# A change to a kernel

A Trainium2 kernel in raw Bass. Each change is traced through the code before it is run; then its result is given, and at the end why.

## The inputs

From the reference program:

~~~python
D_MODEL = 1024
BATCH = 1
SEQ = 1024
DEPTH = 2
GRID_W = 64
CTX_LEN = 256
HEAD_DIM = 64
BRANCH_W = D_MODEL // 2
MIX_W = 2 * BRANCH_W
NA_HEADS = BRANCH_W // HEAD_DIM
NA_WIN_ROWS = 8
NA_WIN_COLS = 16
GQA_HEADS = BRANCH_W // HEAD_DIM
GQA_KV_HEADS = 2
GQA_GROUP = GQA_HEADS // GQA_KV_HEADS
GQA_KV_W = GQA_KV_HEADS * HEAD_DIM
ROPE_THETA = 10000.0
ROPE_FREQS = HEAD_DIM // 4
Q_BLOCK = 128
RWKV_HEADS = BRANCH_W // HEAD_DIM
DECAY_LORA = 32
ICLR_LORA = 32
HY_WIDTH = BRANCH_W
HY_ORDER = 2
HY_POS_BANDS = 16
HY_POS_DIM = 1 + 2 * HY_POS_BANDS
HY_FILTER_HIDDEN = 64
HY_DECAY_TARGET = 1e-2
HY_FAST_DECAY_PCT = 0.3
HY_SLOW_DECAY_PCT = 1.5
NORM_EPS = 1e-6
RWKV_GN_EPS = 64e-5
N_ATTN_LAYERS = (DEPTH + 1) // 2
N_REC_LAYERS = DEPTH // 2
ATTN_SPLITS = (BRANCH_W, BRANCH_W, BRANCH_W, BRANCH_W, BRANCH_W, GQA_KV_W, GQA_KV_W, BRANCH_W)
ATTN_IN = 6 * BRANCH_W + 2 * GQA_KV_W
RWKV_SHIFT_W = 3 * BRANCH_W + 2 * DECAY_LORA + 2 * ICLR_LORA
DEPTH_2 = 1
CHUNK = 128
def setup_inputs(seed=0):
    out = dict(first_inputs(seed))
    for name, value in second_inputs(seed + 1).items():
        if name != "x":
            out[name + "_2"] = value
    return out
def setup_inputs(seed=0):
    import zlib
    import numpy as np
    out = dict(_drawn_inputs(seed))
    spreads = {}
    factors = {'gqa_q_gain': 6.051,
     'gqa_k_gain': 5.809,
     'rwkv_w_up': 3.58,
     'rwkv_gn_w': 4.69,
     'rwkv_gn_b': 3.771}
    for name, (base, spread) in spreads.items():
        noise = np.random.default_rng([zlib.crc32(name.encode()), seed]).standard_normal(out[name].shape)
        drawn = base * np.exp(spread * noise) if base else spread * noise
        out[name] = jnp.asarray(drawn.astype(out[name].dtype))
    for name, factor in factors.items():
        out[name] = (out[name] * factor).astype(out[name].dtype)
    return out
~~~

## The kernel

This version passes the check below. Parts that the changes do not touch are left out, as marked.

~~~python
from contextlib import ExitStack
import numpy as np
import concourse.bass as bass
from concourse import mybir
F32 = mybir.dt.float32
ACT = mybir.ActivationFunctionType
ALU = mybir.AluOpType
AX = mybir.AxisListType
P = 128
D = 1024
KT = D // P
LAT = 1024
CTX = 256
TOK = LAT + CTX
LT = LAT // P
CT = CTX // P
HD = 64
HEADS = 8
HW = HEADS * HD
# ... lines 20 to 31 left out
class Stage:
    def __init__(self, nc, name):
        self.nc, self.name, self.stack, self.sems, self.n = nc, name, ExitStack(), [], 0
    def __enter__(self):
        return self
    def sb(self, name, shape, dt=F32, side="left"):
        return self.stack.enter_context(self.nc.sbuf_tensor(f"{self.name}_{name}", shape, dt, side=side))
    def ps(self, name, shape=(P, 512), dt=F32):
        return self.stack.enter_context(self.nc.psum_tensor(f"{self.name}_{name}", list(shape), dt))
# ... lines 41 to 119 left out
def norm_stage(nc, name, ident, tiles, xT, x_of, y_of=None, gate=None, y_row=None, z_row=None, z_out=None,
               modA=None, modB=None):
# ... lines 122 to 131 left out
        loaded = [st.sem(f"loaded{p}") for p in range(2)]
        row_in = st.sem("row_in")
        z_ready, ss_ready, ms_ready, rt_ready, xn_ready, trans, evac, stored, dve_seq, zz = (st.sem(n) for n in (
            "z_ready", "ss_ready", "ms_ready", "rt_ready", "xn_ready", "trans", "evac", "stored", "dve_seq", "zz"))
# ... lines 136 to 236 left out
        stored = [st.sem(f"stored{r}") for r in range(R)]
# ... lines 238 to 306 left out
        loaded = [st.sem(f"loaded{p}") for p in range(2)]
        gains_in, ss_ready, ms_ready, rt_ready, roped, trans, evac_a, evac_v, stored, dve_seq = (st.sem(n) for n in (
            "gains_in", "ss_ready", "ms_ready", "rt_ready", "roped", "trans", "evac_a", "evac_v", "stored", "dve_seq"))
# ... lines 310 to 392 left out
def attention_stage(nc, name, ident, loops, K, nk, units, loads, NLOAD, kv_shared, o_out, window=None, causal=None):
# ... lines 394 to 420 left out
        loaded = [st.sem(f"loaded{s}") for s in range(2)]
        scored, maxed, probs, trans, turned, summed, normed, stored, dve_seq, bias_ready = (st.sem(n) for n in (
            "scored", "maxed", "probs", "trans", "turned", "summed", "normed", "stored", "dve_seq", "bias_ready"))
# ... lines 424 to 426 left out
            tl = units[x]["tiles"]
# ... lines 428 to 494 left out
                                mm = pe.matmul(po[w % 2][:, 0:HD], probT[w % 2][:, t, :], v[ks][:, u["tiles"][t], :],
                                               start=(t == 0), stop=(t == len(u["tiles"]) - 1))
# ... lines 497 to 566 left out
        zeroed, filled, stored = (st.sem(n) for n in ("zeroed", "filled", "stored"))
# ... lines 568 to 649 left out
        loaded = [st.sem(f"loaded{p}") for p in range(2)]
# ... lines 651 to 690 left out
NF = 9
C = 64
NCH = TOK // C
CCH = CTX // C
# ... lines 695 to 697 left out
        zeroed, stored = st.sem("zeroed"), st.sem("stored")
# ... lines 699 to 708 left out
def rwkv_feature_stage(nc, ap, ident, U2, FE, segments):
    with Stage(nc, "feat") as st:
# ... lines 711 to 746 left out
        for tiles, row0, out0 in segments:
            with nc.Fori(0, tiles) as i:
                with nc.Block() as block:
                    @block.sync
                    def _(sp):
                        for a in range(3):
# ... lines 753 to 761 stand in the diff
                        nc.scalar.activation(lora[:, 0:64], s[:, 1536:1600], ACT.Tanh)
                        nc.scalar.copy(lora[:, 64:128], s[:, 1600:1664]).then_inc(tanh, 1)
                        act.wait_ge(trans, 1)
                        nc.scalar.copy(loraT[:, :], pt[:, 0:P]).then_inc(turned, 1)
                        nc.scalar.copy(f[:, 0, :], s[:, 0:512])
# ... lines 767 to 774 left out
                    def _(pe):
                        pe.wait_ge(tanh, 1)
                        pe.transpose(pt[:, 0:P], lora[:, :], ident[:, :]).then_inc(trans, 1)
                        pe.wait_ge(turned, 1)
# ... lines 779 to 782 left out
                    def _(dve):
# ... lines 784 to 804 left out
                        for d in range(2):
                            dve.tensor_scalar(f[:, 3 + 3 * d, :], z[:, d, :], -float(np.exp(-0.5)), None, ALU.mult)
                            link(dve.tensor_tensor(f[:, 5 + 3 * d, :], f[:, 2, :], z[:, 2 + d, :], ALU.mult))
                            link(dve.scalar_tensor_tensor(out=z[:, 2 + d, :], in0=z[:, 2 + d, :], scalar=-1.0, in1=ka_row[:, :], op0=ALU.add, op1=ALU.mult))
                            link(dve.scalar_tensor_tensor(out=f[:, 4 + 3 * d, :], in0=z[:, 2 + d, :], scalar=1.0, in1=k, op0=ALU.add, op1=ALU.mult))
# ... lines 810 to 844 stand in the diff
                sp.dma_start(tri[:, :, :], ap["tri"]).then_inc(const_in, 16)
                sp.dma_start(lev[:, :, :, :], ap["lev"]).then_inc(const_in, 16)
                sp.dma_start(lev0[:, :, :], ap["lev0"]).then_inc(const_in, 16)
                sp.dma_start(keep[:, :, :, :], ap["keep"]).then_inc(const_in, 16)
                sp.wait_ge(const_in, 64)
            @block.vector
            def _(dve):
# ... lines 852 to 1061 stand in the diff
        lev[:, 0, n] = same & (s // b < t // b)
        lev[:, 1, n] = same & (s // b > t // b)
    lev0 = -np.stack([lev[:, 0, 0].T, lev[:, 1, 0].T], 1)
    return tri, keep, lev, np.ascontiguousarray(lev0)
# ... lines 1066 to 1069 left out
def hyena_conv3_stage(nc, ap, U2, HX):
    W3 = 3 * HW
    with Stage(nc, "conv3") as st:
# ... lines 1073 to 1075 left out
        const_in, stored = st.sem("const_in"), st.sem("stored")
        loaded = [st.sem(f"loaded{p}") for p in range(2)]
        done = [st.sem(f"done{p}") for p in range(2)]
        seq = [st.sem(f"seq{p}") for p in range(2)]
# ... lines 1080 to 1115 left out
def hyena_stage(nc, ap, HX, O):
    with Stage(nc, "hy") as st:
        z = st.sb("z", [P, LT, HW])
        with Stage(nc, "hyp") as sr:
# ... lines 1120 to 1124 left out
            KS = st.sb("KS", [P, 2, 8, HW])
            YS = st.sb("YS", [P, 2, 8, HW])
# ... lines 1127 to 1130 left out
def hyena_filters(nc, ap, HX, z, plus, minus, rk, Kn):
    TWO_PI_HI, TWO_PI_LO = 6.28125, float(2 * np.pi - 6.28125)
    MAGIC = 12582912.0
    with Stage(nc, "hyf") as sf:
# ... lines 1135 to 1145 left out
        ones = sf.sb("ones", [P, P])
# ... lines 1147 to 1151 left out
        small_in, set_, hid_mm, reduced, sine, taps_mm, taps_out, squared, sums, root, seq, z_in, nyq = (sf.sem(n) for n in names)
# ... lines 1153 to 1262 left out
        bank = [ss.ps(f"bank{i}") for i in range(6)]
        f_in = [ss.sem(f"f_in{b}") for b in range(2)]
        k_mm, k_out, z_mm, z_out, seq = (ss.sem(n) for n in ("k_mm", "k_out", "z_mm", "z_out", "seq"))
# ... lines 1266 to 1358 left out
def hyena_inverse(nc, ap, order, HX, YS, z, O):
    with Stage(nc, f"inv{order}") as st:
# ... lines 1361 to 1367 left out
        mm_done, out, stored, seq = (st.sem(n) for n in ("mm_done", "out", "stored", "seq"))
# ... lines 1369 to 1373 left out
        with nc.Fori(0, LT // 2) as m:
            with nc.Block() as block:
# ... lines 1376 to 1393 left out
                def _(dve):
                    link = Linked(dve, seq)
                    for b in range(2):
# ... lines 1397 to 1402 left out
                        dve.tensor_tensor(zt if O is None else tb, tb, x[b][:, :].unsqueeze(1), ALU.mult).then_inc(out, 1)
# ... lines 1404 to 1426 left out
def rwkv_readout_stage(nc, ap, FE, Y, O):
    GN_EPS = 64e-5
    with Stage(nc, "read") as st:
# ... lines 1430 to 1434 left out
        const_in, ms_ready, rt_ready, centred, squared, done, stored = (st.sem(n) for n in (
            "const_in", "ms_ready", "rt_ready", "centred", "squared", "done", "stored"))
        loaded = [st.sem(f"loaded{p}") for p in range(2)]
        bonus_in = [st.sem(f"bonus_in{p}") for p in range(2)]
        seq, pseq = st.sem("seq"), st.sem("pseq")
# ... lines 1440 to 1445 left out
                sp.wait_ge(const_in, 48)
        with nc.Fori(0, LT // 2) as i:
# ... lines 1448 to 1460 stand in the diff
                    sp.wait_ge(stored, 32)
                @block.scalar
# ... lines 1463 to 1468 left out
                def heads(x):
                    return x.rearrange("p (h d) -> p h d", d=HD)
                @block.gpsimd
                def _(pool):
# ... lines 1473 to 1479 stand in the diff
                        link(pool.tensor_scalar(f[p][:, 2, :], f[p][:, 2, :], 0.5, None, ALU.mult))
                @block.vector
# ... lines 1482 to 1488 stand in the diff
                        link(dve.tensor_scalar(m[p][:, 0, :], m[p][:, 0, :], 1.0 / HD, None, ALU.mult))
                        dve.tensor_tensor(heads(yy), heads(yy), m[p][:, 0, :].unsqueeze(2).to_broadcast([P, HEADS, HD]), ALU.subtract).then_inc(centred, 1)
                        dve.wait_ge(pseq, 4 * p + 4)
                        link(dve.tensor_reduce(m[p][:, 2, :], heads(f[p][:, 2, :]), AX.X, ALU.add))
                        link(dve.tensor_tensor(heads(f[p][:, 1, :]), heads(f[p][:, 1, :]), m[p][:, 2, :].unsqueeze(2).to_broadcast([P, HEADS, HD]), ALU.mult))
# ... lines 1494 to 1503 left out
def forget_stage(nc, ap, U3, keep):
    with Stage(nc, "forget") as st:
# ... lines 1506 to 1508 left out
        tri = st.sb("tri", [P, P])
        ones = st.sb("ones", [P, P])
        pc = st.ps("pc")
        loaded, x_ready, exped, lns, lf, mm_done, seq = (st.sem(n) for n in ("loaded", "x_ready", "exped", "lns", "lf", "mm_done", "seq"))
        with nc.Block() as block:
            @block.sync
            def _(sp):
                sp.dma_start(f[:, :, :], U3[:, 2560:2568].rearrange("(n p) h -> p n h", p=P)).then_inc(loaded, 16)
                sp.dma_start(b[:, :], ap["b_forget_2"][0].partition_broadcast(P)).then_inc(loaded, 16)
                sp.dma_start(tri[:, :], ap["tri128"]).then_inc(loaded, 16)
            @block.scalar
            def _(act):
                act.wait_ge(x_ready, 1)
                nc.scalar.activation(g[:, :, :], g[:, :, :], ACT.Exp).then_inc(exped, 1)
# ... lines 1523 to 1525 left out
            def _(dve):
# ... lines 1527 to 1534 left out
                dve.tensor_tensor(f[:, :, :], f[:, :, :], g[:, :, :], ALU.subtract).then_inc(lf, 1)
# ... lines 1536 to 1538 left out
            def _(pe):
                pe.wait_ge(lf, 1)
                pe.wait_ge(loaded, 48)
                pe.wait_ge(seq, 1)
# ... lines 1543 to 1553 left out
        loaded = [st.sem(f"loaded{p}") for p in range(2)]
        filled = [st.sem(f"filled{p}") for p in range(2)]
        trans, evac, stored = (st.sem(n) for n in ("trans", "evac", "stored"))
# ... lines 1557 to 1625 left out
        tri = st.sb("tri", [P, P])
# ... lines 1627 to 1630 left out
        const_in, trans, gelu, centred, squared, ms_ready, rt_ready, v_ready, mixed, done, stored, seq = (st.sem(n) for n in (
            "const_in", "trans", "gelu", "centred", "squared", "ms_ready", "rt_ready", "v_ready", "mixed", "done", "stored", "seq"))
        loaded = [st.sem(f"loaded{p}") for p in range(2)]
# ... lines 1634 to 1707 left out
def merge_stage(nc, ident, O, xT, gain):
    with Stage(nc, "merge") as st:
# ... lines 1710 to 1714 left out
        loaded = [st.sem(f"loaded{p}") for p in range(2)]
        ss_ready, ms_ready, rt_ready, scaled, trans, evac, seq = (st.sem(n) for n in ("ss_ready", "ms_ready", "rt_ready", "scaled", "trans", "evac", "seq"))
        with nc.Fori(0, LT // 2) as i:
            with nc.Block() as block:
# ... lines 1719 to 1749 left out
                def _(pe):
                    for n in range(4):
                        pe.wait_ge(scaled, n + 1)
# ... lines 1753 to 1816 left out
def build(nc, ap, out, scratch, part="ab"):
    U1 = scratch("U1", (TOK, ATTN_IN))
    QT = scratch("QT", (13 * P, TOK))
    REP = scratch("REP", (HEADS, PADR, HD, P))
    O1 = scratch("O1", (TOK, D))
# ... lines 1822 to 1828 stand in the diff
    Y2 = scratch("Y2", (LAT, D))
    H0 = scratch("H0", (LAT, D))
    U3 = scratch("U3", (LAT, BLK_IN))
    QF = scratch("QF", (2 * HEADS, KF, LAT))
    O3 = scratch("O3", (LAT, D))
# ... lines 1834 to 1840 left out
    with Stage(nc, "main") as st:
        ident = st.sb("ident", [P, P])
# ... lines 1843 to 1845 left out
        with nc.Block() as block:
            @block.sync
            def _(sp):
                sp.dma_start(ident[:, :], ap["ident"]).then_inc(const_in, 16)
                for g, (src, lo, hi) in enumerate((("pre_mix_gain_2", 0, 8), ("pre_ffn_gain_2", 0, 8), ("out_norm_a_gain_2", 0, 4), ("out_norm_b_gain_2", 4, 8))):
                    to = {0: 0, 1: 2, 2: 1, 3: 1}[g]
                    sp.dma_start(gains[:, to, lo:hi], cols(ap[src][0]), allow_slow_non_contiguous=True).then_inc(const_in, 16)
# ... lines 1853 to 1911 left out
def constants():
    tri, keep, lev, lev0 = scan_constants()
    feats, window, dft, idft, alt = hyena_constants()
    s, t = np.meshgrid(np.arange(P), np.arange(P), indexing="ij")
    return dict(ident=np.eye(P, dtype=np.float32), rope=rope_table(), window_mask=window_mask(), tri=tri, keep=keep, lev=lev, lev0=lev0,
                hy_feats=feats, hy_window=window, dft=dft, idft=idft, alternate=alt,
                tri128=(s <= t).astype(np.float32),
                causal_mask=np.where(s >= t, 0.0, -1e30).astype(np.float32))
# ... lines 1920 to 1940 left out
~~~

## The check

Each version is built for the chip and then run in the instruction-level simulator with its race detector on. The run must end, and the outputs must be finite and agree with the reference within bounds. A version can fail by a data race, a semaphore race, a deadlock, NaN or inf, wrong values, a read of memory that it has not written, or a refusal by the build. The simulator fills memory that was never written with NaN and refuses most reads of bytes that still belong to an earlier tile.

## Change 1, to the kernel above

~~~diff
--- before.py
+++ after.py
@@ -753,9 +753,11 @@
                             src = U2[row0 + a - 1:row0 + a - 1 + tiles * P, 0:RW].rearrange("(n p) d -> n p d", p=P)
                             sp.dma_start(u[a][:, :], src[i]).then_inc(loaded, 16)
                         sp.wait_ge(done, 1)
-                        dst = FE[out0:out0 + tiles * P, :, :].rearrange("(n p) f d -> n p f d", p=P)
-                        sp.dma_start(dst[i], f[:, :, :]).then_inc(stored, 16)
-                        sp.wait_ge(stored, 16)
+                        dst = FE[out0:out0 + tiles * P].rearrange("(n p) b (x d) -> n p b x d", p=P, d=HD)
+                        heads = f[:, :, :].rearrange("p f (a b d) -> p b (f a) d", b=2, d=HD)
+                        for b in range(2):
+                            sp.dma_start(dst[i][:, b], heads[:, b]).then_inc(stored, 16)
+                        sp.wait_ge(stored, 32)
                     @block.scalar
                     def _(act):
                         act.wait_ge(shifted, 1)
@@ -810,35 +812,38 @@
                         dve.sem_inc(done, 1)
                 st.clear()
 def rwkv_scan_stage(nc, ap, ident, FE, Y):
-    W = HEADS * C
+    NP2 = HEADS // 2
+    W = NP2 * P
     LEV = 6
     with Stage(nc, "scan") as st:
-        tri = st.sb("tri", [C, 4, C])
-        lev = st.sb("lev", [C, 2, LEV, C])
-        lev0 = st.sb("lev0", [C, 2, C])
-        keep = st.sb("keep", [C, 2, 2, C])
-        ones = st.sb("ones", [C, 1])
-        S = [st.sb(f"S{d}", [C, W]) for d in range(2)]
-        F = [st.sb(f"F{d}", [C, 6, W]) for d in range(2)]
-        ex = [st.sb(f"ex{d}", [C, 3, W]) for d in range(2)]
-        eT = [st.sb(f"eT{d}", [C, HEADS]) for d in range(2)]
-        q4 = [st.sb(f"q4{d}", [C, 4, W]) for d in range(2)]
-        AR = [st.sb(f"AR{d}", [C, HEADS, 2, C]) for d in range(2)]
-        KB = [st.sb(f"KB{d}", [C, 2, W]) for d in range(2)]
-        GB = [st.sb(f"GB{d}", [C, HEADS, 2, C]) for d in range(2)]
-        GK = [st.sb(f"GK{d}", [C, HEADS, 2, C]) for d in range(2)]
-        X = [st.sb(f"X{d}", [C, LEV, W]) for d in range(2)]
-        T = [st.sb(f"T{d}", [C, W]) for d in range(2)]
-        TT = [st.sb(f"TT{d}", [C, W]) for d in range(2)]
-        Pm = [st.sb(f"Pm{d}", [C, W]) for d in range(2)]
-        Wm = [st.sb(f"Wm{d}", [C, W]) for d in range(2)]
-        Un = [st.sb(f"Un{d}", [C, W]) for d in range(2)]
-        Yo = [st.sb(f"Yo{d}", [C, W]) for d in range(2)]
-        bank = [[st.ps(f"bank{d}{b}", (C, 512)) for b in range(4)] for d in range(2)]
+        tri = st.sb("tri", [P, 4, P])
+        lev = st.sb("lev", [P, 2, LEV, P])
+        lev0 = st.sb("lev0", [P, 2, P])
+        keep = st.sb("keep", [P, 2, 2, P])
+        ones = st.sb("ones", [P, P])
+        S = [st.sb(f"S{d}", [P, W]) for d in range(2)]
+        F = [[st.sb(f"F{d}{c}", [P, 6, NP2, C]) for c in range(2)] for d in range(2)]
+        ex = [st.sb(f"ex{d}", [P, 3, NP2, C]) for d in range(2)]
+        eT = [st.sb(f"eT{d}", [P, W]) for d in range(2)]
+        LW = [st.sb(f"LW{d}", [P, NP2, P]) for d in range(2)]
+        V = [st.sb(f"V{d}", [P, NP2, P]) for d in range(2)]
+        q4 = [st.sb(f"q4{d}", [P, 4, NP2, P]) for d in range(2)]
+        AR = [st.sb(f"AR{d}", [P, NP2, 2, P]) for d in range(2)]
+        KB = [st.sb(f"KB{d}", [P, 2, W]) for d in range(2)]
+        GB = [st.sb(f"GB{d}", [P, NP2, 2, P]) for d in range(2)]
+        GK = [st.sb(f"GK{d}", [P, NP2, 2, P]) for d in range(2)]
+        X = [st.sb(f"X{d}", [P, LEV, W]) for d in range(2)]
+        T = [st.sb(f"T{d}", [P, W]) for d in range(2)]
+        TT = [st.sb(f"TT{d}", [P, W]) for d in range(2)]
+        Pm = [st.sb(f"Pm{d}", [P, W]) for d in range(2)]
+        Wm = [st.sb(f"Wm{d}", [P, W]) for d in range(2)]
+        Un = [st.sb(f"Un{d}", [P, W]) for d in range(2)]
+        Yo = [st.sb(f"Yo{d}", [P, NP2, P]) for d in range(2)]
+        bank = [[st.ps(f"bank{d}{b}") for b in range(4)] for d in range(2)]
         const_in, cleared = st.sem("const_in"), st.sem("cleared")
         e = [{n: st.sem(f"{n}{d}") for n in (
-            "loaded", "sums", "exps", "scaled", "turned", "turned_a", "turned_v", "grams", "masked", "levels", "mb", "t0",
-            "p_mm", "p_out", "dt_mm", "dt_out", "w_mm", "w_out", "u_mm", "u_out", "ys_mm", "y_out", "stored", "seq")} for d in range(2)]
+            "loaded", "blocks", "sums", "exps", "scaled", "turned", "turned_a", "turned_v", "grams", "masked", "levels", "mb", "t0",
+            "p_mm", "p_out", "dt_mm", "dt_out", "w_mm", "w_out", "u_mm", "u_out", "ys_mm", "y_out", "s_out", "stored", "seq")} for d in range(2)]
         with nc.Block() as block:
             @block.sync
             def _(sp):
@@ -852,210 +857,242 @@
                 dve.memset(ones[:, :], 1.0).then_inc(cleared, 1)
                 for d in range(2):
                     dve.memset(S[d][:, :], 0.0).then_inc(cleared, 1)
-                dve.wait_ge(cleared, 3)
+                    dve.memset(LW[d][:, :, :], 0.0).then_inc(cleared, 1)
+                    dve.memset(V[d][:, :, :], 0.0).then_inc(cleared, 1)
+                    dve.memset(q4[d][:, :, :, :], 0.0).then_inc(cleared, 1)
+                dve.wait_ge(cleared, 9)
         st.clear()
-        FEv = FE.rearrange("(n c) f d -> n c f d", c=C)
-        def hc(h):
-            return slice(h * C, (h + 1) * C)
-        def chunk(i, nb, emit):
-            at = (i, nb)
+        FEv = FE.rearrange("(n c) b f -> n c b f", c=C)
+        def hp(h):
+            return slice(h * P, (h + 1) * P)
+        HALF = [slice(0, C), slice(C, P)]
+        def chunks(at, emit):
             with nc.Block() as block:
                 @block.sync
                 def _(sp):
-                    for d in range(2):
-                        sp.dma_start(F[d][:, 0:3, :], FEv[at[d]][:, 0:3, :]).then_inc(e[d]["loaded"], 16)
-                        sp.dma_start(F[d][:, 3:6, :], FEv[at[d]][:, 3 + 3 * d:6 + 3 * d, :]).then_inc(e[d]["loaded"], 16)
+                    for c in range(2):
+                        for d in range(2):
+                            for b in range(2):
+                                sp.dma_start(F[d][c][HALF[b], 0:3, :, :], FEv[at(d, c)][:, b, 0:3 * 256]).then_inc(e[d]["loaded"], 16)
+                                sp.dma_start(F[d][c][HALF[b], 3:6, :, :], FEv[at(d, c)][:, b, (3 + 3 * d) * 256:(6 + 3 * d) * 256]).then_inc(e[d]["loaded"], 16)
                     if emit:
-                        for d in range(2):
-                            sp.wait_ge(e[d]["y_out"], 1)
-                            yv = Y[d].rearrange("(n c) w -> n c w", c=C)
-                            sp.dma_start(yv[at[d] - CCH], Yo[d][:, :]).then_inc(e[d]["stored"], 16)
-                        for d in range(2):
-                            sp.wait_ge(e[d]["stored"], 16)
+                        for c in range(2):
+                            for d in range(2):
+                                sp.wait_ge(e[d]["y_out"], c + 1)
+                                yv = Y[d].rearrange("(n c) (a b w) -> n b c a w", c=C, b=2, w=HD)
+                                for b in range(2):
+                                    sp.dma_start(yv[at(d, c) - CCH, b], Yo[d][HALF[b], :, HALF[b]]).then_inc(e[d]["stored"], 16)
+                        for d in range(2):
+                            sp.wait_ge(e[d]["stored"], 64)
                 @block.tensor
                 def _(pe):
-                    for d in range(2):
-                        s, b = e[d], bank[d]
-                        pe.wait_ge(s["loaded"], 32)
-                        pe.matmul(b[0][:, :], tri[:, 2 * d, :], F[d][:, 3, :], start=True, stop=True)
-                        pe.matmul(b[1][:, :], tri[:, 2 * d + 1, :], F[d][:, 3, :], start=True, stop=True)
-                        for h in range(HEADS):
-                            mm = pe.matmul(b[2][:, h:h + 1], F[d][:, 3, hc(h)], ones[:, :], start=True, stop=True)
-                        mm.then_inc(s["sums"], 1)
-                    for d in range(2):
-                        s, b = e[d], bank[d]
-                        for x, to in ((0, 3), (1, 0), (2, 1), (3, 2)):
-                            pe.wait_ge(s["scaled"], x + 1)
-                            if x == 1:
-                                pe.wait_ge(s["exps"], 4)
-                            for h in range(HEADS):
-                                mm = pe.transpose(b[to][:, hc(h)], q4[d][:, x, hc(h)], ident[0:C, 0:C])
-                            mm.then_inc(s["turned"], 1)
-                    for d in range(2):
-                        s, b = e[d], bank[d]
-                        pe.wait_ge(s["turned_a"], 2)
-                        pe.wait_ge(s["turned_v"], 2)
-                        for x, base in ((1, 0), (0, 2)):
-                            for h in range(HEADS):
-                                mm = pe.matmul(b[base + h // 4][:, (h % 4) * 2 * C:(h % 4 + 1) * 2 * C], KB[d][:, x, hc(h)],
-                                               AR[d][:, h, :, :].rearrange("p a t -> p (a t)"), start=True, stop=True)
-                            mm.then_inc(s["grams"], 1)
-                    for d in range(2):
-                        s, b = e[d], bank[d]
-                        pe.wait_ge(s["masked"], 1)
-                        for h in range(HEADS):
-                            mm = pe.matmul(b[0][:, hc(h)], AR[d][:, h, 0, :], KB[d][:, 1, hc(h)], start=True, stop=True)
-                        mm.then_inc(s["mb"], 1)
-                    for l in range(1, LEV):
+                    for c in range(2):
+                        for d in range(2):
+                            s, b, f = e[d], bank[d], F[d][c]
+                            pe.wait_ge(s["loaded"], 64 * (c + 1))
+                            if c:
+                                pe.wait_ge(s["s_out"], 1)
+                                if emit:
+                                    pe.wait_ge(s["y_out"], 1)
+                            lw = f[:, 3, :, :].rearrange("p a j -> p (a j)")
+                            pe.matmul(b[0][:, 0:256], tri[:, 2 * d, :], lw, start=True, stop=True)
+                            pe.matmul(b[1][:, 0:256], tri[:, 2 * d + 1, :], lw, start=True, stop=True)
+                            pe.wait_ge(s["blocks"], 4 * c + 2)
+                            for h in range(NP2):
+                                mm = pe.matmul(b[2][:, hp(h)], LW[d][:, h, :], ones[:, :], start=True, stop=True)
+                            mm.then_inc(s["sums"], 1)
                         for d in range(2):
                             s, b = e[d], bank[d]
-                            pe.wait_ge(s["levels"], l + 2)
-                            pe.wait_ge(s["t0"], 1)
-                            pe.wait_ge(s["masked"], 4)
-                            if l > 1:
-                                pe.wait_ge(s["dt_out"], l - 1)
-                            for h in range(HEADS):
-                                mm = pe.matmul(b[1][:, hc(h)], X[d][:, l, hc(h)], T[d][:, hc(h)], start=True, stop=True)
-                            mm.then_inc(s["p_mm"], 1)
+                            for x, to in ((0, 3), (1, 0), (2, 1), (3, 2)):
+                                pe.wait_ge(s["scaled"], 8 * c + 2 * x + 2)
+                                if x == 1:
+                                    pe.wait_ge(s["exps"], 4 * c + 4)
+                                for h in range(NP2):
+                                    mm = pe.transpose(b[to][:, hp(h)], q4[d][:, x, h, :], ident[:, :])
+                                mm.then_inc(s["turned"], 1)
                         for d in range(2):
                             s, b = e[d], bank[d]
-                            pe.wait_ge(s["p_out"], l)
-                            for h in range(HEADS):
-                                if l < LEV - 1:
-                                    pe.matmul(b[2][:, hc(h)], TT[d][:, hc(h)], Pm[d][:, hc(h)], start=True, stop=True)
-                                mm = pe.matmul(b[3][:, hc(h)], Pm[d][:, hc(h)], TT[d][:, hc(h)], start=True, stop=True)
-                            mm.then_inc(s["dt_mm"], 1)
-                    for d in range(2):
-                        s, b = e[d], bank[d]
-                        for h in range(HEADS):
-                            pe.matmul(b[0][:, hc(h)], AR[d][:, h, 0, :], S[d][:, hc(h)], start=True, stop=False)
-                            mm = pe.matmul(b[0][:, hc(h)], GK[d][:, h, 0, :], F[d][:, 1, hc(h)], start=False, stop=True)
-                        mm.then_inc(s["w_mm"], 1)
-                    for d in range(2):
-                        s, b = e[d], bank[d]
-                        pe.wait_ge(s["w_out"], 1)
-                        pe.wait_ge(s["dt_out"], LEV - 1)
-                        for h in range(HEADS):
-                            mm = pe.matmul(b[1][:, hc(h)], TT[d][:, hc(h)], Wm[d][:, hc(h)], start=True, stop=True)
-                        mm.then_inc(s["u_mm"], 1)
-                    for d in range(2):
-                        s, b = e[d], bank[d]
-                        pe.wait_ge(s["u_out"], 1)
-                        if emit:
-                            for h in range(HEADS):
-                                pe.matmul(b[2][:, hc(h)], AR[d][:, h, 1, :], S[d][:, hc(h)], start=True, stop=False)
-                                pe.matmul(b[2][:, hc(h)], GK[d][:, h, 1, :], F[d][:, 1, hc(h)], start=False, stop=False)
-                                mm = pe.matmul(b[2][:, hc(h)], GB[d][:, h, 1, :], Un[d][:, hc(h)], start=False, stop=True)
-                        for h in range(HEADS):
-                            pe.matmul(b[3][:, hc(h)], ident[0:C, 0:C], S[d][:, hc(h)], start=True, stop=False)
-                            pe.matmul(b[3][:, hc(h)], q4[d][:, 2, hc(h)], F[d][:, 1, hc(h)], start=False, stop=False)
-                            mm = pe.matmul(b[3][:, hc(h)], q4[d][:, 3, hc(h)], Un[d][:, hc(h)], start=False, stop=True)
-                        mm.then_inc(s["ys_mm"], 1)
+                            pe.wait_ge(s["turned_a"], 2 * c + 2)
+                            pe.wait_ge(s["turned_v"], 2 * c + 2)
+                            for x, base in ((1, 0), (0, 2)):
+                                for h in range(NP2):
+                                    mm = pe.matmul(b[base + h // 2][:, (h % 2) * 2 * P:(h % 2 + 1) * 2 * P], KB[d][:, x, hp(h)],
+                                                   AR[d][:, h, :, :].rearrange("p a t -> p (a t)"), start=True, stop=True)
+                                mm.then_inc(s["grams"], 1)
+                        for d in range(2):
+                            s, b = e[d], bank[d]
+                            pe.wait_ge(s["masked"], 4 * c + 1)
+                            for h in range(NP2):
+                                mm = pe.matmul(b[0][:, hp(h)], AR[d][:, h, 0, :], KB[d][:, 1, hp(h)], start=True, stop=True)
+                            mm.then_inc(s["mb"], 1)
+                        for l in range(1, LEV):
+                            for d in range(2):
+                                s, b = e[d], bank[d]
+                                pe.wait_ge(s["levels"], 7 * c + l + 2)
+                                pe.wait_ge(s["t0"], c + 1)
+                                pe.wait_ge(s["masked"], 4 * c + 4)
+                                if l > 1:
+                                    pe.wait_ge(s["dt_out"], 5 * c + l - 1)
+                                for h in range(NP2):
+                                    mm = pe.matmul(b[1][:, hp(h)], X[d][:, l, hp(h)], T[d][:, hp(h)], start=True, stop=True)
+                                mm.then_inc(s["p_mm"], 1)
+                            for d in range(2):
+                                s, b = e[d], bank[d]
+                                pe.wait_ge(s["p_out"], 5 * c + l)
+                                for h in range(NP2):
+                                    if l < LEV - 1:
+                                        pe.matmul(b[2][:, hp(h)], TT[d][:, hp(h)], Pm[d][:, hp(h)], start=True, stop=True)
+                                    mm = pe.matmul(b[3][:, hp(h)], Pm[d][:, hp(h)], TT[d][:, hp(h)], start=True, stop=True)
+                                mm.then_inc(s["dt_mm"], 1)
+                        for d in range(2):
+                            s, b = e[d], bank[d]
+                            pe.wait_ge(s["blocks"], 4 * c + 4)
+                            for h in range(NP2):
+                                pe.matmul(b[0][:, hp(h)], AR[d][:, h, 0, :], S[d][:, hp(h)], start=True, stop=False)
+                                mm = pe.matmul(b[0][:, hp(h)], GK[d][:, h, 0, :], V[d][:, h, :], start=False, stop=True)
+                            mm.then_inc(s["w_mm"], 1)
+                        for d in range(2):
+                            s, b = e[d], bank[d]
+                            pe.wait_ge(s["w_out"], c + 1)
+                            pe.wait_ge(s["dt_out"], 5 * c + LEV - 1)
+                            for h in range(NP2):
+                                mm = pe.matmul(b[1][:, hp(h)], TT[d][:, hp(h)], Wm[d][:, hp(h)], start=True, stop=True)
+                            mm.then_inc(s["u_mm"], 1)
+                        for d in range(2):
+                            s, b = e[d], bank[d]
+                            pe.wait_ge(s["u_out"], c + 1)
+                            if emit:
+                                for h in range(NP2):
+                                    pe.matmul(b[2][:, hp(h)], AR[d][:, h, 1, :], S[d][:, hp(h)], start=True, stop=False)
+                                    pe.matmul(b[2][:, hp(h)], GK[d][:, h, 1, :], V[d][:, h, :], start=False, stop=False)
+                                    mm = pe.matmul(b[2][:, hp(h)], GB[d][:, h, 1, :], Un[d][:, hp(h)], start=False, stop=True)
+                            for h in range(NP2):
+                                pe.matmul(b[3][:, hp(h)], ident[:, :], S[d][:, hp(h)], start=True, stop=False)
+                                pe.matmul(b[3][:, hp(h)], q4[d][:, 2, h, :], V[d][:, h, :], start=False, stop=False)
+                                mm = pe.matmul(b[3][:, hp(h)], q4[d][:, 3, h, :], Un[d][:, hp(h)], start=False, stop=True)
+                            mm.then_inc(s["ys_mm"], 1)
                 @block.scalar
                 def _(act):
-                    for d in range(2):
-                        s, b = e[d], bank[d]
-                        act.wait_ge(s["sums"], 1)
-                        nc.scalar.activation(ex[d][:, 0, :], b[1][:, :], ACT.Exp).then_inc(s["exps"], 1)
-                        nc.scalar.activation(ex[d][:, 1, :], b[0][:, :], ACT.Exp).then_inc(s["exps"], 1)
-                        nc.scalar.activation(ex[d][:, 2, :], b[0][:, :], ACT.Exp, scale=-1.0).then_inc(s["exps"], 1)
-                        nc.scalar.activation(eT[d][:, :], b[2][:, 0:HEADS], ACT.Exp).then_inc(s["exps"], 1)
-                    for d in range(2):
-                        s, b = e[d], bank[d]
-                        for x, of in ((0, 3), (1, 0)):
-                            act.wait_ge(s["turned"], x + 1)
-                            nc.scalar.copy(AR[d][:, :, x, :], b[of][:, :].rearrange("p (h t) -> p h t", t=C)).then_inc(s["turned_a"], 1)
-                    for l in range(1, LEV):
+                    for c in range(2):
                         for d in range(2):
                             s, b = e[d], bank[d]
-                            act.wait_ge(s["p_mm"], l)
-                            if l > 1:
-                                act.wait_ge(s["dt_mm"], l - 1)
-                            nc.scalar.copy(Pm[d][:, :], b[1][:, :]).then_inc(s["p_out"], 1)
-                    for d in range(2):
-                        s, b = e[d], bank[d]
-                        act.wait_ge(s["w_mm"], 1)
-                        nc.scalar.copy(Wm[d][:, :], b[0][:, :]).then_inc(s["w_out"], 1)
-                    if emit:
+                            act.wait_ge(s["sums"], c + 1)
+                            flat = [ex[d][:, x, :, :].rearrange("p a j -> p (a j)") for x in range(3)]
+                            nc.scalar.activation(flat[0], b[1][:, 0:256], ACT.Exp).then_inc(s["exps"], 1)
+                            nc.scalar.activation(flat[1], b[0][:, 0:256], ACT.Exp).then_inc(s["exps"], 1)
+                            nc.scalar.activation(flat[2], b[0][:, 0:256], ACT.Exp, scale=-1.0).then_inc(s["exps"], 1)
+                            nc.scalar.activation(eT[d][:, :], b[2][:, :], ACT.Exp).then_inc(s["exps"], 1)
                         for d in range(2):
                             s, b = e[d], bank[d]
-                            act.wait_ge(s["ys_mm"], 1)
-                            nc.scalar.copy(Yo[d][:, :], b[2][:, :]).then_inc(s["y_out"], 1)
+                            for x, of in ((0, 3), (1, 0)):
+                                act.wait_ge(s["turned"], 4 * c + x + 1)
+                                nc.scalar.copy(AR[d][:, :, x, :], b[of][:, :].rearrange("p (h t) -> p h t", t=P)).then_inc(s["turned_a"], 1)
+                        for l in range(1, LEV):
+                            for d in range(2):
+                                s, b = e[d], bank[d]
+                                act.wait_ge(s["p_mm"], 5 * c + l)
+                                if l > 1:
+                                    act.wait_ge(s["dt_mm"], 5 * c + l - 1)
+                                nc.scalar.copy(Pm[d][:, :], b[1][:, :]).then_inc(s["p_out"], 1)
+                        for d in range(2):
+                            s, b = e[d], bank[d]
+                            act.wait_ge(s["w_mm"], c + 1)
+                            nc.scalar.copy(Wm[d][:, :], b[0][:, :]).then_inc(s["w_out"], 1)
+                        if emit:
+                            for d in range(2):
+                                s, b = e[d], bank[d]
+                                act.wait_ge(s["ys_mm"], c + 1)
+                                if c:
+                                    act.wait_ge(s["stored"], 32)
+                                nc.scalar.copy(Yo[d][:, :, :].rearrange("p a w -> p (a w)"), b[2][:, :]).then_inc(s["y_out"], 1)
                 @block.gpsimd
                 def _(pool):
-                    for d in range(2):
-                        s = e[d]
-                        pool.wait_ge(s["masked"], 2)
-                        for l in range(LEV):
-                            pool.tensor_tensor(X[d][:, l, :].rearrange("p (h t) -> p h t", t=C), GB[d][:, :, 0, :],
-                                               lev[:, d, l:l + 1, :].to_broadcast([C, HEADS, C]), ALU.mult).then_inc(s["levels"], 1)
-                            if l == 0:
-                                pool.wait_ge(s["levels"], 1)
-                                pool.tensor_tensor(TT[d][:, :].rearrange("p (h t) -> p h t", t=C),
-                                                   ident[0:C, 0:C].unsqueeze(1).to_broadcast([C, HEADS, C]),
-                                                   X[d][:, 0, :].rearrange("p (h t) -> p h t", t=C), ALU.subtract).then_inc(s["levels"], 1)
+                    for c in range(2):
+                        for d in range(2):
+                            s = e[d]
+                            pool.wait_ge(s["loaded"], 64 * (c + 1))
+                            if c:
+                                pool.wait_ge(s["ys_mm"], 1)
+                            for fld, to in ((3, LW), (1, V)):
+                                for b in range(2):
+                                    pool.tensor_copy(to[d][HALF[b], :, HALF[b]], F[d][c][HALF[b], fld, :, :]).then_inc(s["blocks"], 1)
+                        for d in range(2):
+                            s = e[d]
+                            pool.wait_ge(s["masked"], 4 * c + 2)
+                            for l in range(LEV):
+                                pool.tensor_tensor(X[d][:, l, :].rearrange("p (h t) -> p h t", t=P), GB[d][:, :, 0, :],
+                                                   lev[:, d, l:l + 1, :].to_broadcast([P, NP2, P]), ALU.mult).then_inc(s["levels"], 1)
+                                if l == 0:
+                                    pool.wait_ge(s["levels"], 7 * c + 1)
+                                    pool.tensor_tensor(TT[d][:, :].rearrange("p (h t) -> p h t", t=P),
+                                                       ident[:, :].unsqueeze(1).to_broadcast([P, NP2, P]),
+                                                       X[d][:, 0, :].rearrange("p (h t) -> p h t", t=P), ALU.subtract).then_inc(s["levels"], 1)
                 @block.vector
                 def _(dve):
                     link = Linked(dve, e[0]["seq"])
-                    for d in range(2):
-                        s = e[d]
-                        dve.wait_ge(s["loaded"], 32)
-                        for x, (fld, ee) in enumerate(((2, 0), (0, 1), (4, 2), (5, 2))):
-                            dve.wait_ge(s["exps"], ee + 1)
-                            dve.tensor_tensor(q4[d][:, x, :], F[d][:, fld, :], ex[d][:, ee, :], ALU.mult).then_inc(s["scaled"], 1)
-                    for d in range(2):
-                        s, b = e[d], bank[d]
-                        for x, of in ((0, 1), (1, 2)):
-                            dve.wait_ge(s["turned"], x + 3)
-                            dve.tensor_copy(KB[d][:, x, :], b[of][:, :]).then_inc(s["turned_v"], 1)
-                    for d in range(2):
-                        s, b = e[d], bank[d]
-                        for g, dst in ((0, GB), (1, GK)):
-                            dve.wait_ge(s["grams"], g + 1)
-                            for hh in range(2):
-                                dve.tensor_tensor(dst[d][:, 4 * hh:4 * hh + 4, :, :].rearrange("p h a t -> p h (a t)"),
-                                                  b[2 * g + hh][:, :].rearrange("p (h x) -> p h x", x=2 * C),
-                                                  keep[:, d, :, :].rearrange("p a t -> p (a t)").unsqueeze(1).to_broadcast([C, 4, 2 * C]),
-                                                  ALU.mult).then_inc(s["masked"], 1)
-                    for d in range(2):
-                        s, b = e[d], bank[d]
-                        dve.wait_ge(s["mb"], 1)
-                        link(dve.tensor_tensor(T[d][:, :].rearrange("p (h t) -> p h t", t=C), b[0][:, :].rearrange("p (h t) -> p h t", t=C),
-                                               lev0[:, d:d + 1, :].to_broadcast([C, HEADS, C]), ALU.mult))
-                        dve.tensor_tensor(T[d][:, :].rearrange("p (h t) -> p h t", t=C), T[d][:, :].rearrange("p (h t) -> p h t", t=C),
-                                          ident[0:C, 0:C].unsqueeze(1).to_broadcast([C, HEADS, C]), ALU.add).then_inc(s["t0"], 1)
-                    for l in range(1, LEV):
+                    for c in range(2):
+                        for d in range(2):
+                            s = e[d]
+                            dve.wait_ge(s["loaded"], 64 * (c + 1))
+                            if c:
+                                dve.wait_ge(s["ys_mm"], 1)
+                            for x, (fld, ee) in enumerate(((2, 0), (0, 1), (4, 2), (5, 2))):
+                                dve.wait_ge(s["exps"], 4 * c + ee + 1)
+                                for b in range(2):
+                                    dve.tensor_tensor(q4[d][HALF[b], x, :, HALF[b]], F[d][c][HALF[b], fld, :, :], ex[d][HALF[b], ee, :, :], ALU.mult).then_inc(s["scaled"], 1)
                         for d in range(2):
                             s, b = e[d], bank[d]
-                            dve.wait_ge(s["dt_mm"], l)
-                            if l == 1:
-                                dve.wait_ge(s["t0"], 1)
-                                dve.wait_ge(s["levels"], 2)
-                            if l < LEV - 1:
-                                dve.tensor_tensor(T[d][:, :], T[d][:, :], b[2][:, :], ALU.subtract)
-                            dve.tensor_tensor(TT[d][:, :], TT[d][:, :], b[3][:, :], ALU.subtract).then_inc(s["dt_out"], 1)
-                            dve.wait_ge(s["dt_out"], l)
-                    for d in range(2):
-                        s, b = e[d], bank[d]
-                        dve.wait_ge(s["u_mm"], 1)
-                        dve.tensor_scalar(Un[d][:, :], b[1][:, :], -1.0, None, ALU.mult).then_inc(s["u_out"], 1)
-                    for d in range(2):
-                        s, b = e[d], bank[d]
-                        dve.wait_ge(s["ys_mm"], 1)
-                        link(dve.tensor_tensor(S[d][:, :].rearrange("p (h t) -> p h t", t=C), b[3][:, :].rearrange("p (h t) -> p h t", t=C),
-                                               eT[d][:, :].unsqueeze(2).to_broadcast([C, HEADS, C]), ALU.mult))
-        with nc.Fori(0, CCH) as i:
-            chunk(i, i * -1 + (CCH - 1), False)
+                            for x, of in ((0, 1), (1, 2)):
+                                dve.wait_ge(s["turned"], 4 * c + x + 3)
+                                dve.tensor_copy(KB[d][:, x, :], b[of][:, :]).then_inc(s["turned_v"], 1)
+                        for d in range(2):
+                            s, b = e[d], bank[d]
+                            for g, dst in ((0, GB), (1, GK)):
+                                dve.wait_ge(s["grams"], 2 * c + g + 1)
+                                for hh in range(2):
+                                    dve.tensor_tensor(dst[d][:, 2 * hh:2 * hh + 2, :, :].rearrange("p h a t -> p h (a t)"),
+                                                      b[2 * g + hh][:, :].rearrange("p (h x) -> p h x", x=2 * P),
+                                                      keep[:, d, :, :].rearrange("p a t -> p (a t)").unsqueeze(1).to_broadcast([P, 2, 2 * P]),
+                                                      ALU.mult).then_inc(s["masked"], 1)
+                        for d in range(2):
+                            s, b = e[d], bank[d]
+                            dve.wait_ge(s["mb"], c + 1)
+                            link(dve.tensor_tensor(T[d][:, :].rearrange("p (h t) -> p h t", t=P), b[0][:, :].rearrange("p (h t) -> p h t", t=P),
+                                                   lev0[:, d:d + 1, :].to_broadcast([P, NP2, P]), ALU.mult))
+                            dve.tensor_tensor(T[d][:, :].rearrange("p (h t) -> p h t", t=P), T[d][:, :].rearrange("p (h t) -> p h t", t=P),
+                                              ident[:, :].unsqueeze(1).to_broadcast([P, NP2, P]), ALU.add).then_inc(s["t0"], 1)
+                        for l in range(1, LEV):
+                            for d in range(2):
+                                s, b = e[d], bank[d]
+                                dve.wait_ge(s["dt_mm"], 5 * c + l)
+                                if l == 1:
+                                    dve.wait_ge(s["t0"], c + 1)
+                                    dve.wait_ge(s["levels"], 7 * c + 2)
+                                if l < LEV - 1:
+                                    dve.tensor_tensor(T[d][:, :], T[d][:, :], b[2][:, :], ALU.subtract)
+                                dve.tensor_tensor(TT[d][:, :], TT[d][:, :], b[3][:, :], ALU.subtract).then_inc(s["dt_out"], 1)
+                                dve.wait_ge(s["dt_out"], 5 * c + l)
+                        for d in range(2):
+                            s, b = e[d], bank[d]
+                            dve.wait_ge(s["u_mm"], c + 1)
+                            dve.tensor_scalar(Un[d][:, :], b[1][:, :], -1.0, None, ALU.mult).then_inc(s["u_out"], 1)
+                        for d in range(2):
+                            s, b = e[d], bank[d]
+                            dve.wait_ge(s["ys_mm"], c + 1)
+                            dve.tensor_tensor(S[d][:, :], b[3][:, :], eT[d][:, :], ALU.mult).then_inc(s["s_out"], 1)
+        with nc.Fori(0, CCH // 2) as i:
+            chunks(lambda d, c: i * 2 + c if d == 0 else i * -2 + (CCH - 1 - c), False)
             st.clear()
-        with nc.Fori(CCH, NCH) as i:
-            chunk(i, i * -1 + (NCH - 1 + CCH), True)
+        with nc.Fori(CCH // 2, NCH // 2) as i:
+            chunks(lambda d, c: i * 2 + c if d == 0 else i * -2 + (NCH - 1 + CCH - c), True)
             st.clear()
 def scan_constants():
-    s, t = np.meshgrid(np.arange(C), np.arange(C), indexing="ij")
+    s, t = np.meshgrid(np.arange(P), np.arange(P), indexing="ij")
     f = np.float32
-    tri = np.stack([s <= t, s < t, s >= t, s > t], 1).astype(f)
-    keep = np.stack([np.stack([s < t, s <= t], 1), np.stack([s > t, s >= t], 1)], 1).astype(f)
-    lev = np.zeros((C, 2, 6, C), f)
+    own = s // C == t // C
+    tri = np.stack([own & (s <= t), own & (s < t), own & (s >= t), own & (s > t)], 1).astype(f)
+    keep = np.stack([np.stack([own & (s < t), own & (s <= t)], 1), np.stack([own & (s > t), own & (s >= t)], 1)], 1).astype(f)
+    lev = np.zeros((P, 2, 6, P), f)
     for n in range(6):
         b = 1 << n
         same = (s // (2 * b)) == (t // (2 * b))
@@ -1448,13 +1485,13 @@
             with nc.Block() as block:
                 @block.sync
                 def _(sp):
-                    fe = FE[CTX:TOK].rearrange("(n q p) f d -> n q p f d", q=2, p=P)
+                    fe = FE[CTX:TOK].rearrange("(n q p) b (f a d) -> n q b f p a d", q=2, p=P, a=4, d=HD)
                     for p in range(2):
                         for d in range(2):
                             sp.dma_start(y[p][:, d, :], rows(Y[d], True)[i, p]).then_inc(loaded[p], 16)
-                        sp.dma_start(f[p][:, 0:2, :], fe[i, p][:, 0:2, :]).then_inc(loaded[p], 16)
-                        sp.dma_start(f[p][:, 2, :], fe[i, p][:, 4, :]).then_inc(loaded[p], 16)
-                        sp.dma_start(f[p][:, 3, :], fe[i, p][:, 7, :]).then_inc(loaded[p], 16)
+                        for to, of in enumerate((0, 1, 4, 7)):
+                            for b in range(2):
+                                sp.dma_start(f[p][:, to, :].rearrange("p (a b d) -> p b a d", b=2, d=HD)[:, b], fe[i, p][b, of]).then_inc(loaded[p], 16)
                     for p in range(2):
                         sp.wait_ge(done, p + 1)
                         sp.dma_start(rows(O[0:LAT, 0:HW], True)[i, p], y[p][:, 0, :]).then_inc(stored, 16)
@@ -1473,7 +1510,7 @@
                     for p in range(2):
                         link = Linked(pool, pseq)
                         link.n = 4 * p
-                        pool.wait_ge(loaded[p], 80)
+                        pool.wait_ge(loaded[p], 160)
                         link(pool.tensor_tensor(f[p][:, 2, :], f[p][:, 2, :], f[p][:, 3, :], ALU.add))
                         link(pool.tensor_tensor(f[p][:, 2, :], f[p][:, 2, :], f[p][:, 0, :], ALU.mult))
                         link(pool.tensor_tensor(f[p][:, 2, :], f[p][:, 2, :], cst[:, 2, :], ALU.mult))
@@ -1482,7 +1519,7 @@
                 def _(dve):
                     link = Linked(dve, seq)
                     for p in range(2):
-                        dve.wait_ge(loaded[p], 80)
+                        dve.wait_ge(loaded[p], 160)
                         yy = y[p][:, 0, :]
                         link(dve.tensor_tensor(yy, yy, y[p][:, 1, :], ALU.add))
                         link(dve.tensor_reduce(m[p][:, 0, :], heads(yy), AX.X, ALU.add))
@@ -1822,7 +1859,7 @@
     Y1 = scratch("Y1", (TOK, D))
     X1 = scratch("X1", (LAT, D))
     U2 = scratch("U2", (U2_ROWS, REC_IN))
-    FE = scratch("FE", (TOK, NF, HW))
+    FE = scratch("FE", (TOK, 2, NF * HW // 2))
     YS = [scratch(f"YS{d}", (LAT, HW)) for d in range(2)]
     HX = scratch("HX", (3, LAT, HW))
     O2 = scratch("O2", (LAT, D))
~~~

### Trace

1. The hunks, in order.
- Feature store: `FE` is written per half b, two DMAs on `stored`, wait 32.
- Scan allocation: head pairs on 128 partitions, `F[d][c]` doubled over c, new `LW`, `V`, wide `eT`, `ones`; semaphores `blocks`, `s_out` added.
- Scan memsets: `cleared` goes to 9.
- Scan body: two chunks c=0,1 in one Block, all counts scaled by c, loops halved.
- `scan_constants`: 128 by 128, masked by `own`.
- Readout: eight `FE` loads per tile, `loaded[p]` wait 160.
- `FE` shape is (TOK, 2, 2304).

2. Feature store. `heads` views 512 as a=4, b=2, d=64; f has stride 512 and a has stride 128, so (f a) merges into 36. `heads[:, b]` is [128,36,64], and `dst[i][:, b]` is [128,36,64], since 2304 = 36*64. Both DMAs start after `done`, and the wait of 32 is the whole count. This store matches the new shape.

3. Space. In bytes per partition: constants 2048+6144+1024+2048+512 = 11776; S 4096; F 24576; ex 6144; eT, LW, V 12288; q4 16384; AR, KB, GB, GK 32768; X 24576; the last six pairs 24576. The sum is 157184. The old buffers come to 144964, so growth is about 12 KB. What the main stage holds is left out, so the total cannot be formed. PSUM is still 2*4 banks = 8.

4. Memsets and constants. `ones` plus 2*4 memsets give nine increments, which matches `cleared` 9. `tri` is [128,4,128], `keep` [128,2,2,128], `lev` [128,2,6,128]; the largest 2b is 64, so every level stays inside its own chunk. The off-diagonal blocks of `LW`, `V` and `q4` are zeroed once, and later writes touch only `HALF[b]` by `HALF[b]`. Nothing unwritten is read there.

5. Chunk indices. Forward, context: i=0 gives 0,1; i=1 gives 2,3. Backward: 3-c-2i gives 3,2 then 1,0. In the latent loop i runs 2..9: forward 4,5 to 18,19; backward 23-c-2i gives 19,18 at i=2 and 5,4 at i=9. Subtracting CCH=4 stays within 0..15.

6. Loads of F. The sync engine runs `for c`, `for d`, `for b` with two `dma_start` each, all on `e[d]["loaded"]`, and has no wait inside this nest. Per d there are eight DMAs: four for c=0 (64) and four for c=1 (another 64), so the final value is 128. Destination [64,3,4,64] meets source [64,768]: 768 elements each, though of different rank. The Trainium skill does not say whether the builder demands equal rank.

7. Is `pe.wait_ge(s["loaded"], 64 * (c + 1))` tied to the c=0 loads? At c=0 it asks for 64 while DMAs worth 128 may be in flight. Each DMA posts its 16 increments from separate engines that finish independently. The Trainium skill's DMA page says completion is not FIFO per issuing engine, and that two in-flight DMAs sharing one semaphore let such a wait pass early, filled by the later DMA's early engine completions.

For d=0, three c=0 loads plus one c=1 load also make 64. `F[0][0]` can then be incomplete when `tri` is multiplied by `lw`. Does any line hold back the c=1 DMAs? `F[d][1]` is a separate buffer, and the first sync wait, `y_out`, comes only after all loads and only if `emit`. Nothing does.

8. The same wait stands on the pool (`LW`, `V` copies) and on vector (`q4` products). Vector also needs `exps`, and that chain begins at PE's own ambiguous wait. Only the c=1 wait of 128 is the full count. The old body had two DMAs per d and waited for 32, all of them, so the ambiguity is new. It is present from the first Fori trip.

9. `stored` deserves the same question. For c=0 there are two stores per d, 32. Scalar's `act.wait_ge(s["stored"], 32)` precedes the c=1 copy to `Yo`; the c=1 stores need `y_out` 2, which that copy raises. No c=1 store is in flight at that wait, so 32 is exact, and 64 is the end.

10. Bank reuse at c=1. Bank 0's last reader is the `Wm` copy, covered by PE's `w_out` wait before u_mm. Bank 1 is read by `Un`, covered by `u_out`. Bank 2 is read by `Yo`, covered by `y_out` when `emit`, and otherwise by `dt_out`. Bank 3 is read by the S update, covered by `s_out` 1.

11. SBUF reuse at c=1. Pool rewrites `LW` and `V`, and vector rewrites `q4`, only after `ys_mm` 1, past PE's last c=0 use. `eT` and `ex` are rewritten after `sums` 2, which follows `s_out` 1. `blocks` is 4 per chunk: 4c+2 covers both `LW` copies, 4c+4 covers `V`. `scaled` is 8 per chunk, `levels` 7, `masked` 4, `turned` 4, `p_mm` and `dt_out` 5; each multiplier agrees.

12. Deadlock and operands. Scalar's c=1 wait on `stored` is fed by sync after `y_out` 1, which scalar has already raised. Pool's c=1 wait on `ys_mm` is fed by c=0 work only. No cycle appears. Vector halves start at partition 64 for both SBUF inputs, so they share a quadrant; pool touches SBUF alone.

13. Arithmetic. `LW` block transposed times `ones` gives the per-key total in every column, so `eT` as [128,512] multiplies S directly; zero cross blocks remain zero through the masked grams. With complete loads the values look right.

14. Readout. Two Y loads plus 4*2 field loads make 10*16 = 160, which both printed waits use. `fe[i, p][b, of]` is [128,4,64], equal to the destination view.

15. Weighing. The shared `loaded` semaphore, waited at half its in-flight total, is there on every schedule as a wait that different increments can meet. An actual early read of `F` is its consequence on some schedules. Lesser risk: the load's unequal ranks at the build. The forecast is a semaphore race on `loaded` in the scan's first trip.

Verdict before the run: it fails with a semaphore race (chance of passing: 8 in 100).

### Result

The version failed with a semaphore race.

~~~text
SemaphoreRace: SP (I-6868) increments semaphore 153:scan_loaded0 from 64 to 80 and is not ordered after DVE (I-7683)'s wait for it >= 64, which can be met by SP (I-6822) (incremented it to 16), SP (I-6827) (incremented it to 32), SP (I-6832) (incremented it to 48), SP (I-6837) (incremented it to 64) and also by SP (I-6827) (incremented it to 32), SP (I-6832) (incremented it to 48), SP (I-6837) (incremented it to 64) and this update: on hardware the wait may pass after either.
~~~

## Trying a fix

Step 7 already found this fault. The message's SP (I-6868), raising scan_loaded0 from 64 to 80, is the first c=1 load for d=0. DVE (I-7683)'s wait for 64 is the vector wait of step 8. The repair tried here counts each chunk's loads separately.

~~~diff
--- before.py
+++ after.py
@@ -843,5 +843,5 @@
         const_in, cleared = st.sem("const_in"), st.sem("cleared")
         e = [{n: st.sem(f"{n}{d}") for n in (
-            "loaded", "blocks", "sums", "exps", "scaled", "turned", "turned_a", "turned_v", "grams", "masked", "levels", "mb", "t0",
+            "loaded_0", "loaded_1", "blocks", "sums", "exps", "scaled", "turned", "turned_a", "turned_v", "grams", "masked", "levels", "mb", "t0",
             "p_mm", "p_out", "dt_mm", "dt_out", "w_mm", "w_out", "u_mm", "u_out", "ys_mm", "y_out", "s_out", "stored", "seq")} for d in range(2)]
         with nc.Block() as block:
@@ -874,6 +874,6 @@
                         for d in range(2):
                             for b in range(2):
-                                sp.dma_start(F[d][c][HALF[b], 0:3, :, :], FEv[at(d, c)][:, b, 0:3 * 256]).then_inc(e[d]["loaded"], 16)
-                                sp.dma_start(F[d][c][HALF[b], 3:6, :, :], FEv[at(d, c)][:, b, (3 + 3 * d) * 256:(6 + 3 * d) * 256]).then_inc(e[d]["loaded"], 16)
+                                sp.dma_start(F[d][c][HALF[b], 0:3, :, :], FEv[at(d, c)][:, b, 0:3 * 256]).then_inc(e[d][f"loaded_{c}"], 16)
+                                sp.dma_start(F[d][c][HALF[b], 3:6, :, :], FEv[at(d, c)][:, b, (3 + 3 * d) * 256:(6 + 3 * d) * 256]).then_inc(e[d][f"loaded_{c}"], 16)
                     if emit:
                         for c in range(2):
@@ -890,5 +890,5 @@
                         for d in range(2):
                             s, b, f = e[d], bank[d], F[d][c]
-                            pe.wait_ge(s["loaded"], 64 * (c + 1))
+                            pe.wait_ge(s[f"loaded_{c}"], 64)
                             if c:
                                 pe.wait_ge(s["s_out"], 1)
@@ -1011,5 +1011,5 @@
                         for d in range(2):
                             s = e[d]
-                            pool.wait_ge(s["loaded"], 64 * (c + 1))
+                            pool.wait_ge(s[f"loaded_{c}"], 64)
                             if c:
                                 pool.wait_ge(s["ys_mm"], 1)
@@ -1034,5 +1034,5 @@
                         for d in range(2):
                             s = e[d]
-                            dve.wait_ge(s["loaded"], 64 * (c + 1))
+                            dve.wait_ge(s[f"loaded_{c}"], 64)
                             if c:
                                 dve.wait_ge(s["ys_mm"], 1)
~~~

Each direction and chunk now has its own semaphore with exactly four loads, so 64 is its whole total and no c=1 increment can meet a c=0 wait. All six uses move together. Two more semaphores are allocated. The bank and buffer reuse at c=1 recounts cleanly. What remains is a wrong value or a race in the long new body that the first message hid; a pass is likely. Chance of passing: 86 in 100.

The patched version failed with a data race.

~~~text
RaceCondition: Serialization hazard (Pool instruction with Q7 core 0 reading SBUF partitions 64-79 then Pool instruction with Q7 core 4 reading SBUF partitions 64-79): the earlier instruction is Pool instruction #56 and engine Pool is only synchronized with Pool instructions through #54 when the current instruction issues; two Q7 cores both reading, or both writing, the same 16 SBUF partitions at the same time can corrupt data and hang the Pool engine (seen on trn2 hardware). Make the Pool engine wait for the earlier instruction's completion before it issues the current one.
Earlier instruction:
I-7633 :  PL TensorCopy out=[dt.float32@scan_V1_set+32832:[[512, 64], [128, 4], [1, 64]]] in=[dt.float32@scan_F10_set+98560:[[1536, 64], [1, 256]]]  update:S[scan_blocks1]++1
Current instruction:
[cut]
~~~

### A second try, on top of the first

The semaphore race is gone; the first cause held, and it had hidden another fault. The message, whose current instruction is cut, names I-7633, Pool #56, a 64-partition copy into scan_V1 raising scan_blocks1. Its Q7 cores are counted from partition 64, so core 0 serves 64-79. In a 128-partition instruction core 4 serves them: likely the first X tensor_tensor, the next printed Pool instruction. That waits only for masked, reached through PE's wait for blocks of 4 * c + 2, the two LW copies; the V copies, #55 and #56, stay open. The change's HALF[b] tensor_copy line set this off. Pool must see blocks reach 4 * c + 4 for both directions before any X. Waiting after each direction's copies covers both chunks; a wait on s alone inside the levels loop would miss d=1.

~~~diff
--- before.py
+++ after.py
@@ -1017,4 +1017,5 @@
                                 for b in range(2):
                                     pool.tensor_copy(to[d][HALF[b], :, HALF[b]], F[d][c][HALF[b], fld, :, :]).then_inc(s["blocks"], 1)
+                            pool.wait_ge(s["blocks"], 4 * c + 4)
                         for d in range(2):
                             s = e[d]
~~~

Four copies per direction and chunk give 4 and 8, exactly the new wait, and only Pool's earlier copies feed it, so it cannot deadlock. Between half copies the partitions are disjoint or served by the same core. The c=1 copies follow ys_mm, which PE raises after seeing levels 7 in both directions. Left over are the step from the last X into the next trip, resting on the Block's end, and wrong values not yet compared. Chance of passing: 85 in 100.

The patched version passed the check.

The run confirms that both faults are gone in the simulator: the six `loaded` edits removed the first, the added `blocks` wait the second. It was not run on a chip. The patch cures both and keeps all loads issued ahead. The new wait stands inside the `for d` loop, so Pool also holds d=1's copies until d=0's complete. Waiting on each direction's `blocks` after that loop instead would also stand before every `X` operation and would not hold d=1's copies for d=0's.

## Why change 1 failed

For the loads, the DMA page cited in step 7 asks for one semaphore per in-flight slot. The old body was safe because its wait of 32 was the full count for each direction. A run on the chip could be harmed too: that page records stale data read this way on trn2.

The second fault has its own rule. In a Pool compute instruction the Q7 cores are counted from the operand's start partition, so a copy on `HALF[1]` and a full-width operation give the same 16 partitions to different cores. The Trainium skill's GPSIMD page says that consecutive Pool instructions are no barrier between cores, and that a wait on the earlier one's completion must stand between them where the later one reads partitions that a different core wrote. By the message, two cores reading the same 16 partitions at once can corrupt data and hang the Pool engine, as seen on trn2 hardware. Before the change the printed Pool operations of the scan all started at partition 0 with one width, so each partition kept its core.

The trace in hindsight. Step 7 decided the first result, and step 8 extended it to vector, the engine that the message names. Step 6's doubt about unequal ranks is settled: the build accepted the loads, which the patched version keeps. Step 3 formed no space total because the main stage was left out; the patched version was built with the same buffers.

The trace did not ask about Pool copies that start at partition 64 beside full-width Pool operations. Step 12 noted that Pool touches SBUF alone, and step 11 counted `blocks` for PE's use of `LW` and `V`, not for Pool's own next instruction. The run of the first try showed that this stops the version as well. In the other direction, from the c=0 `X` work to the c=1 copies, the order was already there: PE raises `ys_mm` only after it has seen `levels` 7 in both directions.

To carry over. When a loop body is doubled and its loads are all issued ahead, check whether a wait for the first half's count shares a semaphore with the second half's DMAs. A partial count on a semaphore with more DMAs in flight, which are not ordered after the wait or after the counted DMAs, proves nothing about which of them landed. When Pool instructions change their start partition, check that Pool waits for the completion of the earlier ones wherever a partition changes its core.
